# A change to a kernel

A Trainium2 kernel in raw Bass. Each change is traced through the code before it is run; then its result is given, and at the end why.

## The inputs

From the reference program:

~~~python
D_MODEL = 1024
BATCH = 1
SEQ = 512
DEPTH = 1
DA_HEADS = 8
DA_HEAD_DIM = 64
DA_V_DIM = 2 * DA_HEAD_DIM
DA_QK_WIDTH = DA_HEADS * 2 * DA_HEAD_DIM
DA_V_WIDTH = DA_HEADS * DA_V_DIM
DA_Q_BLOCK = 128
SSD_D_INNER = 2 * D_MODEL
SSD_HEAD_DIM = 64
SSD_HEADS = SSD_D_INNER // SSD_HEAD_DIM
SSD_GROUPS = 4
SSD_HEADS_PER_GROUP = SSD_HEADS // SSD_GROUPS
SSD_D_STATE = 128
SSD_BC_WIDTH = SSD_GROUPS * SSD_D_STATE
SSD_XBC_WIDTH = SSD_D_INNER + 2 * SSD_BC_WIDTH
SSD_CONV = 4
SSD_CHUNK = 256
DT_MIN = 0.001
DT_MAX = 0.1
N_BRANCHES = 2
IN_SPLITS = (DA_QK_WIDTH, DA_QK_WIDTH, DA_V_WIDTH, SSD_D_INNER, SSD_XBC_WIDTH, SSD_HEADS, N_BRANCHES * D_MODEL)
IN_WIDTH = sum(IN_SPLITS)
PEER_N_KEYS = 128
PEER_N_EXPERTS = PEER_N_KEYS * PEER_N_KEYS
PEER_HEADS = 8
PEER_TOPK = 16
PEER_QUERY_DIM = 256
PEER_HALF_DIM = PEER_QUERY_DIM // 2
PEER_TOKEN_BLOCK = 512
ALPHA = (2 * DEPTH) ** 0.25
BETA = (8 * DEPTH) ** -0.25
EPS = 1e-5
DEPTH_2 = 2
CHUNK = 64
N_MIXERS = 2
NEG = -1e30
def setup_inputs(seed=0):
    out = dict(first_inputs(seed))
    for name, value in second_inputs(seed + 1).items():
        if name != "x":
            out[name + "_2"] = value
    return out
def setup_inputs(seed=0):
    import zlib
    import numpy as np
    out = dict(_drawn_inputs(seed))
    spreads = {}
    factors = {'b_ada': 5.397,
     'conv_b': 8.0,
     'd_skip': 8.0,
     'ssd_norm_w': 6.539,
     'lambda_q1': 5.484,
     'lambda_k1': 8.0,
     'lambda_q2': 8.0,
     'lambda_k2': 8.0,
     'da_subln_w': 7.525,
     'rw_w2_2': 8.0,
     'rw_a0_2': 8.0,
     'rw_k_k_2': 8.0,
     'rw_k_a_2': 8.0,
     'rw_gn_w_2': 8.0,
     'rw_gn_b_2': 23.952,
     'ml_conv_b_2': 8.0,
     'ml_b_i_2': 64.0,
     'ml_hn_w_2': 8.0}
    for name, (base, spread) in spreads.items():
        noise = np.random.default_rng([zlib.crc32(name.encode()), seed]).standard_normal(out[name].shape)
        drawn = base * np.exp(spread * noise) if base else spread * noise
        out[name] = jnp.asarray(drawn.astype(out[name].dtype))
    for name, factor in factors.items():
        out[name] = (out[name] * factor).astype(out[name].dtype)
    return out
~~~

## The kernel

This version passes the check below. Parts that the changes do not touch are left out, as marked.

~~~python
from contextlib import ExitStack
import numpy as np
import concourse.bass as bass
from concourse import mybir
ALU = mybir.AluOpType
ACT = mybir.ActivationFunctionType
AX_X = mybir.AxisListType.X
F32 = mybir.dt.float32
F32R = mybir.dt.float32r
I32 = mybir.dt.int32
U32 = mybir.dt.uint32
P = 128
# ... lines 13 to 316 left out
    def add(n, *steps):
        order.extend((name, n, who) for name, who in steps)
# ... lines 319 to 372 left out
def branches_phase(nc, io, C, late):
# ... lines 374 to 379 left out
    with Phase(nc, "br") as ph:
# ... lines 381 to 433 left out
        with ph.block() as block:
# ... lines 435 to 670 left out
                def keep(name, n, dst, func=ACT.Copy, part=slice(None), **kw):
                    act.wait_ge(rounds, R.index[name, n] + 1)
                    nc.scalar.activation(dst, of(name, n)[:, part], func, **kw).then_inc(kept_s, 1)
# ... lines 674 to 826 left out
            def _(dve):
                link = Chain(dve, chain_s)
                tt, ts, stt = nc.vector.tensor_tensor, nc.vector.tensor_scalar, nc.vector.scalar_tensor_tensor
                def read(name, n):
                    dve.wait_ge(rounds, R.index[name, n] + 1)
                    return of(name, n)
                def kept(ins, name, n):
                    ins.then_inc(kept_v, 1)
                    dve.wait_ge(kept_v, R.place[name, n])
                def scale_and_max(p, qb):
                    n = (qb + 1) * P
                    for j in range(2):
                        kept(stt(out=probs(qb)[:, j], in0=C.dist[:, S - n:S], scalar=C.nslope[:, p:p + 1],
                                 in1=read(f"s{qb}{j}", p)[:, 0:n], op0=ALU.mult, op1=ALU.add), f"s{qb}{j}", p)
# ... lines 841 to 853 left out
                def keep_cb(g):
                    for sb in range(TB):
                        src, a = read(f"cb{sb}", g), CB_AT[sb]
# ... lines 857 to 883 left out
                def output_tile(t):
# ... lines 885 to 887 left out
                    kept(stt(out=x, in0=x, scalar=C.v("d_skip", t), in1=read("yp", t), op0=ALU.mult, op1=ALU.add),
# ... lines 889 to 902 left out
                def output_norm(p):
                    kept(stt(out=osb[:], in0=osb[:], scalar=C.subln[:], in1=read("ob", p), op0=ALU.mult, op1=ALU.mult),
                         "ob", p)
                def group_norm(g):
                    src = read("gb", g)
# ... lines 908 to 922 left out
                kept(ts(t0, read("dt", 0)[0:32], C.v("head_ssd", 0)[0:32], None, ALU.add), "dt", 0)
# ... lines 924 to 1219 left out
        x_high, x_low, w_high, w_low, projected, kept, squared, added, summed = (ph.sem(n) for n in (
            "x_high", "x_low", "w_high", "w_low", "projected", "kept", "squared", "added", "summed"))
# ... lines 1222 to 1285 left out
                def add(t):
                    dve.wait_ge(squared, t + 1)
                    if t >= 2:
                        dve.wait_ge(added, t - 1)
                    nc.vector.tensor_tensor(total[:], total[:], sq[:, t % 2], ALU.add).then_inc(added, 1)
# ... lines 1291 to 2237 left out
                def add(t):
                    dve.wait_ge(squared, t + 1)
                    if t >= 2:
                        dve.wait_ge(added, t - 1)
                    nc.vector.tensor_tensor(total, total, sq[:, t % 2], ALU.add).then_inc(added, 1)
# ... lines 2243 to 2290 left out
        (small_loaded, diff_s, small_mixed, small_done, mixed, x_high, x_low, freed, w_high, w_low, projected, kept) = (
            ph.sem(n) for n in ("small_loaded", "diff", "small_mixed", "small_done", "mixed", "x_high", "x_low", "freed",
                                "w_high", "w_low", "projected", "kept"))
# ... lines 2294 to 2409 left out
                product(nc, sacc[0:32, 3], ws[:, :, 256:288], small[2], KT).then_inc(small_done, 1)
                for t in range(TILES):
                    n, slot = t // KT, t % SLOTS
                    pe.wait_ge(w_low, t + 1)
                    if t >= BANKS:
                        pe.wait_ge(kept, t - BANKS + 1)
                    out = acc[:, t % BANKS]
                    for k in range(KT):
                        j = KT * n + k
                        if t % KT == 0:
                            pe.wait_ge(x_low, j + 1)
                        nc.tensor.matmul(out, wh[:, slot, k], xh[:, j % RING], start=(k == 0), stop=False)
                        nc.tensor.matmul(out, wh[:, slot, k], xl[:, j % RING], start=False, stop=False)
                        last = nc.tensor.matmul(out, wt[:, slot, k], xh[:, j % RING], start=False, stop=(k == KT - 1))
                        if t % KT == KT - 1 and k < KT - 1:
                            last.then_inc(freed, 1)
                    last.then_inc(projected, 1)
                    if t in COLUMNS_AFTER:
                        c = COLUMNS_AFTER[t]
                        pe.wait_ge(small_kept, 4)
                        pe.wait_ge(stepped, KT * (c + 1))
                        for m in range(4):
                            last = nc.tensor.matmul(mods[:, 4 * c + m:4 * c + m + 1],
                                                    part[:, c % ADA_PARTS, m * P:(m + 1) * P], C.ones[:, 0:1],
                                                    start=True, stop=True)
                        last.then_inc(columns_s, 1)
            @block.scalar
            def _(act):
                def w_highs(t):
                    if t >= TILES:
                        return
                    act.wait_ge(loaded[t % SLOTS], 16 * (t // SLOTS + 1))
                    if t >= SLOTS:
                        act.wait_ge(projected, t - SLOTS + 1)
                    nc.scalar.activation(wh[:, t % SLOTS], wf[:, t % SLOTS], ACT.Copy).then_inc(w_high, 1)
                def high(j):
                    act.wait_ge(mixed, j + 1)
                    if j >= RING:
                        n, k = divmod(j - RING, KT)
                        act.wait_ge(freed, (KT - 1) * n + k + 1) if k < KT - 1 else act.wait_ge(projected, KT * (n + 1))
                    nc.scalar.activation(xh[:, j % RING], stage[:, j % STAGE], ACT.Copy).then_inc(x_high, 1)
                rms_root(nc, C, small_n).then_inc(rooted, 1)
                act.wait_ge(inverted, 1)
                rms_expand(nc, small_n, row).then_inc(f_row, 1)
                for k in range(KT):
                    act.wait_ge(scaled, k + 1)
                    nc.scalar.activation(C.H[:, k], stage[:, k % STAGE], ACT.Identity, bias=C.m(1, 0, k)).then_inc(h_made, 1)
                    if k == 3:
                        w_highs(0)
                w_highs(1)
                act.wait_ge(small_done, 1)
                nc.scalar.activation(wl[:], sacc[0:64, 0], ACT.Tanh).then_inc(small_kept, 1)
                for j in range(KT):
                    high(j)
                act.wait_ge(small_done, 2)
                nc.scalar.activation(al[:], sacc[0:64, 1], ACT.Copy).then_inc(small_kept, 1)
                act.wait_ge(small_done, 4)
                nc.scalar.activation(gl[:], sacc[:, 2], ACT.Sigmoid).then_inc(small_kept, 1)
                nc.scalar.activation(gl2[:], sacc[0:32, 3], ACT.Sigmoid).then_inc(small_kept, 1)
                for t in range(TILES):
                    n, m = divmod(t, KT)
                    if m == KT - 1 and n < 2:
                        for k in range(RING - KT, KT):
                            high(KT * (n + 1) + k)
                    w_highs(t + SLOTS)
                    if t + SLOTS >= TILES:
                        act.wait_ge(projected, t + 1)
                    nc.scalar.activation(rkv[:, t], acc[:, t % BANKS], ACT.Copy).then_inc(kept, 1)
                    if m == 1 and n < 2:
                        for k in range(RING - KT):
                            high(KT * (n + 1) + k)
RW_PAIRS = KT
RW_BANKS = 6
RW_PAIRED = {"at", "x0", "akt", "x1", "x2", "x3", "x4", "x5", "q1", "q2", "q3", "q4", "q5", "m1", "arb", "ark", "p", "qm",
             "ht", "ft"}
def rwkv_order():
    order = []
    def add(j, *steps):
        order.extend((name, j, who) for name, who in steps)
    add(0, ("lw", "s"), ("la", "s"), ("lg", "s"), ("nk", "s"), ("nb", "v"))
# ... lines 2490 to 2514 stand in the diff
        if prv:
            add(i - 1, ("vb", "v"))
        add(i, ("ht", "v"), ("ft", "s"))
    add(RW_PAIRS - 1, ("mu", "v"), ("va", "s"), ("vb", "v"))
    return order
def rwkv_banks(order):
    first, owners, last, at = {}, {}, {}, 0
    for name, j, _ in order:
        size = 2 if name in RW_PAIRED else 1
        if at + size > RW_BANKS:
            at = 0
        held = range(at, at + size)
        first[name, j] = at
        owners[name, j] = sorted({last[b] for b in held if b in last})
        for b in held:
            last[b] = (name, j)
        at += size
    return first, owners
def rwkv_heads_phase(nc, io, C, rkv, wl, al, gl, gl2):
    R = Rounds(rwkv_order())
    FIRST, OWNERS = rwkv_banks(R.order)
    HALVES = (slice(0, 64), slice(64, 128))
    HALF = S // 2
    with Phase(nc, "rw") as ph:
        names = ("out_loaded", "masks", "rounds", "kept_s", "kept_v", "squared", "exps", "decays", "inv_k", "at_bt",
                 "kt_made", "bh_kh", "rt_made", "rk_made", "levels", "g_ready", "given", "y_within", "states", "chained", "y_ready",
                 "y_kept", "squares", "inv_v", "rows_k", "rows_v", "pair_done")
        (out_loaded, masks, rounds, kept_s, kept_v, squared, exps, decays, inv_k, at_bt, kt_made, bh_kh, rt_made,
         rk_made, levels, g_ready, given, y_within, states, chained, y_ready, y_kept, squares, inv_v, rows_k, rows_v, pair_done) = (
            ph.sem(n) for n in names)
        chain_s = ph.sem("chain")
        w2, a2, g2, g2b = lora_weights(C)
        T = {n: ph.sb(n, [P, 2, S]) for n in ("sgw", "a", "sq", "cum", "ce", "dc", "kk", "k2", "ka", "bt", "bon", "AT",
                                              "akt", "x", "y", "q", "bhm", "khm", "vtm", "ht")}
        SAME = {"kt": "sgw", "arb": "a", "rt": "cum", "at": "ce", "kh": "dc", "ark": "kk", "atm": "k2", "bh": "ka",
                "ft": "AT", "m1": "akt", "st": "akt", "p": "x", "qm": "q"}
        T.update({n: T[m] for n, m in SAME.items()})
        gate = ph.sb("gate", [P, 3, S])
        lev = ph.sb("lev", [P, 2, S])
        wc = ph.sb("wc", [P, 2, CHUNKS])
        norm, inv = ph.sb("norm", [P, 2, 2, 8]), ph.sb("inv", [P, 2, 2, 8])
        eps = ph.sb("eps", [P, 1])
        strict64, ident64 = ph.sb("strict64", [P, CHUNK]), ph.sb("ident64", [P, CHUNK])
        level64, lower64 = ph.sb("level64", [P, 6, CHUNK]), ph.sb("lower64", [P, CHUNK])
        bank = ph.ps("bank", [P, RW_BANKS, S])
        gy = ph.ps("gy", [P, 2, S])
        ybank = gy[:, :, HALF:S]
        BY_TIME = {"AT", "akt", "arb", "ark", "p", "qm"}
        BY_TIME_TURNED = {"x", "bhm", "khm", "vtm"}
        BY_HEAD_PARITY = {"q", "m1", "ht", "ft"}
        def buf(name, j):
            return T[name][:, j % 2]
        def chunked(x):
            return x.rearrange("p (c t) -> p c t", t=CHUNK)
        def halves(x):
            return x.rearrange("p (r n) -> p r n", r=2)
        def blocks(x):
            return x.rearrange("p (r m t) -> p r m t", r=2, t=CHUNK)
        def by_parity(x):
            return x.rearrange("p (m b t) -> p b m t", b=2, t=CHUNK)
        def rows_of(name, h, c):
            return c % 2 if name in BY_TIME or name in BY_TIME_TURNED else h
        def columns_of(name, h, c):
            if name in BY_TIME:
                at = h * HALF + (c // 2) * CHUNK
            elif name in BY_TIME_TURNED:
                at = (c // 2) * P + h * CHUNK
            elif name in BY_HEAD_PARITY:
                at = (c % 2) * HALF + (c // 2) * CHUNK
            else:
                at = c * CHUNK
            return slice(at, at + CHUNK)
        def piece(name, j, h, c):
            return T[name][HALVES[rows_of(name, h, c)], j % 2, columns_of(name, h, c)]
        def level_piece(n, h, c):
            return lev[HALVES[c % 2], n % 2, columns_of("AT", h, c)]
        def r_of(j):
            return rkv[:, j]
        def k_of(j):
            return rkv[:, 8 + j]
# ... lines 2595 to 2607 left out
        with ph.block() as block:
# ... lines 2609 to 2615 left out
            def _(pe):
# ... lines 2617 to 2665 left out
                def inputs_of_state(j, c):
                    for h in range(2):
                        out = gy[HALVES[h], c % 2, 0:CHUNK]
                        nc.tensor.matmul(out, piece("bhm", j, h, c), piece("qm", j, h, c), start=True, stop=False)
                        last = nc.tensor.matmul(out, piece("khm", j, h, c), piece("vtm", j, h, c), start=False,
# ... lines 2671 to 2690 left out
                def outputs_within(j):
                    result("ark", j)
                    pe.wait_ge(states, 7 * j + 7)
                    for c in range(CHUNKS):
                        at = (c // 2) * CHUNK
                        for h in range(2):
                            out = ybank[HALVES[h], c % 2, at:at + CHUNK]
                            nc.tensor.matmul(out, piece("qm", j, h, c), piece("arb", j, h, c), start=(c < 2), stop=False)
                            last = nc.tensor.matmul(out, piece("vtm", j, h, c), piece("ark", j, h, c), start=False,
# ... lines 2700 to 2737 left out
                for i in range(RW_PAIRS):
# ... lines 2739 to 2757 left out
                    turn("vtm", i, v_of(i))
                    turn_heads("atm", i, buf("at", i))
# ... lines 2760 to 2763 left out
                    result("vtm", i)
                    product_of("m1", i, "akt", "vtm")
# ... lines 2766 to 2792 left out
                    product_of("arb", i, "bt", "rt")
# ... lines 2794 to 2802 left out
                    product_of("ark", i, "kt", "rt")
# ... lines 2804 to 2807 left out
                    result("y5", i)
                    result("atm", i)
                    product_of("p", i, "y", "atm")
                    result("m1", i)
                    product_of("qm", i, "y", "m1")
                    if prv:
                        pe.wait_ge(rows_v, i)
                        turn("vb", i - 1, buf("bhm", i - 1))
                    result("p", i)
                    result("arb", i)
                    product_of("ht", i, "p", "arb")
                    result("bhm", i)
                    product_of("ft", i, "p", "bhm")
                    chain(i, 0)
                last_pair = RW_PAIRS - 1
                for c in range(1, CHUNKS - 1):
                    chain(last_pair, c)
                outputs_within(last_pair)
                outputs_before(last_pair)
                pe.wait_ge(y_kept, RW_PAIRS)
                block_sums("mu", last_pair, buf("y", last_pair))
                pe.wait_ge(squares, RW_PAIRS)
                head_sums("va", last_pair, buf("x", last_pair))
                pe.wait_ge(rows_v, RW_PAIRS)
                turn("vb", last_pair, buf("bhm", last_pair))
            @block.scalar
            def _(act):
                def keep(name, j, dst, func=ACT.Copy, part=None, **kw):
                    act.wait_ge(rounds, R.index[name, j] + 1)
                    src = of(name, j) if part is None else of(name, j)[:, part]
                    nc.scalar.activation(like(name, dst), src, func, **kw).then_inc(kept_s, 1)
                def square_keys(j):
                    nc.scalar.activation(buf("sq", j), k_of(j), ACT.Square, scale=C.v("k_k", j)).then_inc(squared, 1)
                def decay_rate(j):
                    keep("lw", j, buf("sgw", j), ACT.Sigmoid, bias=C.v("w0", j))
                def in_rate(j):
                    keep("la", j, buf("a", j), ACT.Sigmoid, bias=C.v("a0", j))
                def gates(j):
                    if j >= 3:
                        act.wait_ge(pair_done, j - 2)
                    keep("lg", j, gate[:, j % 3])
                def key_norms(j):
                    keep("nk", j, norm[:, 0, j % 2], ACT.Sqrt, part=slice(0, 8))
                def decay_exps(j):
                    act.wait_ge(decays, j + 1)
                    for dst, src in ((wc[:, j % 2], chunked(buf("cum", j))[:, :, CHUNK - 1]), (buf("ce", j), buf("ce", j)),
                                     (buf("dc", j), buf("dc", j))):
                        nc.scalar.activation(dst, src, ACT.Exp, scale=DECAY).then_inc(exps, 1)
                def total_exps(j):
                    cum = buf("cum", j)
                    nc.scalar.activation(buf("sgw", j), cum, ACT.Exp, scale=-DECAY).then_inc(exps, 1)
                    act.wait_ge(exps, 5 * j + 4)
                    nc.scalar.activation(cum, cum, ACT.Exp, scale=DECAY).then_inc(exps, 1)
                def keep_output(j):
                    act.wait_ge(y_ready, j + 1)
                    nc.scalar.activation(by_parity(buf("y", j)), blocks_of(ybank), ACT.Copy).then_inc(y_kept, 1)
                def square_outputs(j):
                    act.wait_ge(kept_v, R.place["mu", j])
                    nc.scalar.activation(buf("x", j), buf("y", j), ACT.Square).then_inc(squares, 1)
                def output_spread(j):
                    keep("va", j, norm[:, 1, j % 2], ACT.Sqrt, part=slice(0, 8), scale=1.0 / CHUNK, bias=eps[:])
                def expand(made, j, which, dst, done):
                    act.wait_ge(made, j + 1)
                    nc.scalar.activation(dst.rearrange("p (n d) -> p n d", d=CHUNK),
                                         inv[:, which, j % 2].unsqueeze(2).broadcast_to([P, 8, CHUNK]), ACT.Copy
                                         ).then_inc(done, 1)
                act.wait_ge(masks, 1)
                square_keys(0)
                decay_rate(0)
                in_rate(0)
                gates(0)
                key_norms(0)
                expand(inv_k, 0, 0, buf("ka", 0), rows_k)
                decay_exps(0)
                total_exps(0)
                for i in range(RW_PAIRS):
                    prv, nxt = i > 0, i + 1 < RW_PAIRS
                    keep("bhm", i, buf("bhm", i))
                    keep("khm", i, buf("khm", i))
                    keep("q1", i, buf("q", i))
                    keep("y0", i, buf("y", i))
                    keep("vtm", i, buf("vtm", i))
# ... lines 2890 to 2912 stand in the diff
                        square_outputs(i - 1)
                    if nxt:
# ... lines 2915 to 2921 stand in the diff
                        expand(inv_v, i - 1, 1, buf("bhm", i - 1), rows_v)
                    keep("p", i, buf("p", i))
                    keep("qm", i, buf("qm", i))
                    keep("ft", i, buf("ft", i))
                keep_output(RW_PAIRS - 1)
                square_outputs(RW_PAIRS - 1)
                output_spread(RW_PAIRS - 1)
                expand(inv_v, RW_PAIRS - 1, 1, buf("bhm", RW_PAIRS - 1), rows_v)
            @block.gpsimd
            def _(pool):
                for i in range(RW_PAIRS):
                    pool.wait_ge(kept_v, R.place["at", i])
                    for n in range(1, 6):
                        if n > 2:
                            pool.wait_ge(rounds, R.index[f"q{n - 2}", i] + 1)
                        nc.gpsimd.tensor_tensor(chunked(lev[:, n % 2]), chunked(buf("AT", i)), wide(level64[:, n]),
                                                ALU.mult).then_inc(levels, 1)
            @block.vector
            def _(dve):
                link = Chain(dve, chain_s)
                tt = nc.vector.tensor_tensor
                stt = nc.vector.scalar_tensor_tensor
                def read(name, j):
                    dve.wait_ge(rounds, R.index[name, j] + 1)
                    return of(name, j)
                def kept(ins, name, j):
                    ins.then_inc(kept_v, 1)
                    dve.wait_ge(kept_v, R.place[name, j])
                def masked(name, j, dst, mask):
                    kept(tt(blocks(buf(dst, j)), blocks_of(read(name, j)), wide_blocks(mask), ALU.mult), name, j)
                def first_inverse(j):
                    x = buf("x", j)
                    link(tt(by_parity(x), blocks_of(read("x0", j)), wide_blocks(lower64[:]), ALU.mult))
                    kept(tt(chunked(x), chunked(x), wide(ident64[:]), ALU.add), "x0", j)
# ... lines 2956 to 2961 stand in the diff
                    link(tt(buf("ce", j), buf("cum", j), buf("sgw", j), ALU.subtract))
                    cum = chunked(buf("cum", j))
                    tt(chunked(buf("dc", j)), cum[:, :, CHUNK - 1:CHUNK].broadcast_to([P, CHUNKS, CHUNK]), cum,
                       ALU.subtract).then_inc(decays, 1)
                def key_inverse(j):
                    dve.wait_ge(kept_s, R.place["nk", j])
                    link(nc.vector.tensor_scalar(norm[:, 0, j % 2], norm[:, 0, j % 2], 1e-12, None, ALU.max))
                    nc.vector.reciprocal(inv[:, 0, j % 2], norm[:, 0, j % 2]).then_inc(inv_k, 1)
                def weighted_keys(j):
                    dve.wait_ge(kept_s, R.place["la", j])
                    link(nc.vector.tensor_scalar(buf("k2", j), buf("a", j), -1.0, C.v("k_a", j), ALU.add, ALU.mult))
                    link(stt(out=buf("k2", j), in0=buf("k2", j), scalar=1.0, in1=k_of(j), op0=ALU.add, op1=ALU.mult))
                def unit_keys(j):
                    kept(stt(out=buf("kk", j), in0=k_of(j), scalar=C.v("k_k", j), in1=read("nb", j), op0=ALU.mult,
                             op1=ALU.mult), "nb", j)
                    link(tt(buf("ka", j), buf("kk", j), buf("a", j), ALU.mult))
                def first_factors(j):
                    dve.wait_ge(exps, 5 * j + 5)
                    stt(out=buf("at", j), in0=buf("kk", j), scalar=-1.0, in1=buf("ce", j), op0=ALU.mult, op1=ALU.mult)
                    tt(buf("bt", j), buf("ka", j), buf("sgw", j), ALU.mult).then_inc(at_bt, 1)
                def bonus_factors(j):
                    stt(out=buf("sq", j), in0=r_of(j), scalar=C.v("r_k", j), in1=buf("k2", j), op0=ALU.mult,
                        op1=ALU.mult).then_inc(rk_made, 1)
                def reading_factors(j):
                    dve.wait_ge(exps, 5 * j + 5)
                    tt(buf("rt", j), r_of(j), buf("cum", j), ALU.mult).then_inc(rt_made, 1)
                def key_factors(j):
                    tt(buf("kt", j), buf("k2", j), buf("sgw", j), ALU.mult).then_inc(kt_made, 1)
                def end_factors(j):
                    tt(buf("bh", j), buf("ka", j), buf("dc", j), ALU.mult)
                    tt(buf("kh", j), buf("k2", j), buf("dc", j), ALU.mult).then_inc(bh_kh, 1)
                def first_state(j):
                    dve.wait_ge(g_ready, j + 1)
                    nc.vector.tensor_copy(buf("st", j)[:, CHUNK:2 * CHUNK], gy[:, 0, 0:CHUNK]).then_inc(states, 1)
                def next_state(j, c):
                    dve.wait_ge(chained, 6 * j + c)
                    dve.wait_ge(states, 7 * j + c)
                    at = slice(c * CHUNK, (c + 1) * CHUNK)
                    stt(out=buf("st", j)[:, (c + 1) * CHUNK:(c + 2) * CHUNK], in0=buf("st", j)[:, at],
                        scalar=wc[:, j % 2, c:c + 1], in1=gy[:, c % 2, 0:CHUNK], op0=ALU.mult, op1=ALU.add).then_inc(states, 1)
                def center(j):
                    kept(stt(out=buf("y", j), in0=read("mu", j), scalar=-1.0 / CHUNK, in1=buf("y", j), op0=ALU.mult,
                             op1=ALU.add), "mu", j)
                def output_inverse(j):
                    dve.wait_ge(kept_s, R.place["va", j])
                    nc.vector.reciprocal(inv[:, 1, j % 2], norm[:, 1, j % 2]).then_inc(inv_v, 1)
                def output(j):
                    kept(stt(out=buf("y", j), in0=buf("y", j), scalar=C.v("gn_w", j), in1=read("vb", j), op0=ALU.mult,
                             op1=ALU.mult), "vb", j)
                    link(stt(out=buf("y", j), in0=buf("y", j), scalar=C.v("gn_b", j), in1=buf("bon", j), op0=ALU.add,
                             op1=ALU.add))
                    tt(r_of(j), buf("y", j), gate[:, j % 3], ALU.mult).then_inc(pair_done, 1)
                for r in HALVES:
                    link(nc.vector.tensor_copy(strict64[r], C.strict[r, r]))
                    link(nc.vector.tensor_copy(ident64[r], C.ident[r, r]))
                    link(nc.vector.tensor_copy(level64[r], C.level[r, :, r]))
                link(nc.vector.memset(lower64[:], 0.0))
                link(nc.vector.tensor_copy(lower64[:, 0:CHUNK:2], ident64[:, 1:CHUNK:2]))
                nc.vector.memset(eps[:], EPS_GN).then_inc(masks, 1)
                dve.wait_ge(masks, 1)
                decays_of(0)
                weighted_keys(0)
                key_inverse(0)
                unit_keys(0)
                first_factors(0)
                key_factors(0)
                bonus_factors(0)
                end_factors(0)
                for i in range(RW_PAIRS):
                    prv, nxt = i > 0, i + 1 < RW_PAIRS
                    if prv:
                        first_state(i - 1)
                    masked("at", i, "AT", strict64[:])
                    first_inverse(i)
                    if prv:
                        next_state(i - 1, 1)
                    masked("akt", i, "akt", strict64[:])
                    if prv:
                        next_state(i - 1, 2)
                    kept(tt(buf("bon", i), v_of(i), read("bo", i), ALU.mult), "bo", i)
# ... lines 3042 to 3059 stand in the diff
                        weighted_keys(i + 1)
                    masked("arb", i, "arb", C.keep64[:])
                    if nxt:
                        key_inverse(i + 1)
# ... lines 3064 to 3069 stand in the diff
                        unit_keys(i + 1)
                        first_factors(i + 1)
                    if prv:
                        output(i - 1)
                    if nxt:
                        key_factors(i + 1)
                        end_factors(i + 1)
                    kept(tt(blocks(buf("ht", i)), blocks_of(read("ht", i)), by_parity(buf("rt", i)), ALU.add), "ht", i)
                last_pair = RW_PAIRS - 1
                first_state(last_pair)
                for c in range(1, CHUNKS - 1):
                    next_state(last_pair, c)
                center(last_pair)
                output_inverse(last_pair)
                output(last_pair)
ML_PAIRS = 4
ML_TILES = 6 * ML_PAIRS
def mlstm_tiles():
    tiles = []
    for i in range(ML_PAIRS):
        tiles += [("q", i), ("k", i), ("v", 2 * i), ("v", 2 * i + 1), ("g", 2 * i), ("g", 2 * i + 1)]
    return tiles + [("y", t) for t in range(KT)]
def mlstm_rounds():
    order = [("nf", 0, "v"), ("gi", 0, "s"), ("gf", 0, "s")]
    def add(n, *steps):
        order.extend((name, n, who) for name, who in steps)
    for i in range(ML_PAIRS + 1):
        p, cur = i - 1, i < ML_PAIRS
        if cur:
            add(i, ("q", "s"))
        if p >= 0:
            add(2 * p, ("c0", "v"), ("c1", "v"), ("c2", "v"))
        if cur:
            add(i, ("k", "s"))
        if p >= 0:
            add(2 * p + 1, ("c0", "v"), ("c1", "v"), ("c2", "v"))
        if p >= 1:
            add(2 * p - 2, ("f", "v"))
            add(2 * p - 1, ("f", "v"))
        if cur:
            add(2 * i, ("v", "s"))
        if i == 0:
            add(0, ("gt", "s"))
        if p >= 0:
            add(2 * p, ("n", "s"), ("d", "v"))
        if cur:
            add(2 * i + 1, ("v", "s"))
            add(2 * i, ("vt", "s"))
        if p >= 0:
            add(2 * p + 1, ("n", "s"), ("d", "v"))
        if cur:
            add(2 * i, ("g", "s"))
            add(2 * i + 1, ("vt", "s"))
        if p >= 0:
            add(2 * p, ("s", "v"))
        if cur:
            add(2 * i + 1, ("g", "s"))
        if p >= 0:
            add(2 * p + 1, ("s", "v"))
    add(2 * ML_PAIRS - 2, ("f", "v"))
    add(2 * ML_PAIRS - 1, ("f", "v"))
    for t in range(KT):
        add(t, ("y", "v"))
    add(0, ("ss", "v"))
    return order
def mlstm_phase(nc, io, C):
    R = Rounds(mlstm_rounds())
    W = mlstm_tiles()
    BANKS, SLOTS = 8, 2
    PAIRS, LAST = ML_PAIRS, ML_PAIRS - 1
    HELD = 6
    SCORE_AT = [(0, 0, S), (1, 0, 384), (2, 0, 256), (1, 384, P)]
    with Phase(nc, "ml") as ph:
        loaded = C.early["ml"]
        names = ("gates_loaded", "x_high", "x_low", "w_high", "w_low", "rounds", "kept_s", "kept_v", "bias_ready",
                 "front", "logged", "rows_ready", "m_stored", "rows_loaded", "zeroed", "conv_done", "silu_done",
                 "shifted", "exp_done", "weighted", "squared", "var_ready", "rooted", "factor", "f_rows", "out_done",
                 "o_high", "o_low", "n_rooted", "n_inverted", "f_row", "scaled", "x_squared", "added", "presummed")
        (gates_loaded, x_high, x_low, w_high, w_low, rounds, kept_s, kept_v, bias_ready, front, logged, rows_ready,
         m_stored, rows_loaded, zeroed, conv_done, silu_done, shifted, exp_done, weighted, squared, var_ready, rooted,
         factor, f_rows, out_done, o_high, o_low, n_rooted, n_inverted, f_row, scaled, x_squared, added, presummed) = (ph.sem(n) for n in names)
# ... lines 3151 to 3178 left out
        def buf(h):
            return h % 4
        with ph.block() as block:
# ... lines 3182 to 3361 left out
                def keep(name, n, dst, func=ACT.Copy):
                    act.wait_ge(rounds, R.index[name, n] + 1)
                    nc.scalar.activation(dst, of(name, n), func).then_inc(kept_s, 1)
# ... lines 3365 to 3480 left out
            def _(dve):
                link = Chain(dve, chain_s)
                tt, ts, stt = nc.vector.tensor_tensor, nc.vector.tensor_scalar, nc.vector.scalar_tensor_tensor
                def read(name, n):
                    dve.wait_ge(rounds, R.index[name, n] + 1)
                    return of(name, n)
                def kept(ins, name, n):
                    ins.then_inc(kept_v, 1)
                    dve.wait_ge(kept_v, R.place[name, n])
# ... lines 3490 to 3500 left out
                def weights(h):
# ... lines 3502 to 3507 left out
                    def weigh(sb):
                        n, at, width = SCORE_AT[sb]
                        return stt(out=parts[sb], in0=parts[sb], scalar=0.125, in1=read(f"c{n}", h)[:, at:at + width],
# ... lines 3511 to 3525 left out
                def combine(h):
                    r = h % 2
                    d = read("d", h)[:, 0:TB]
# ... lines 3529 to 3533 left out
                def variance(h):
                    r = h % 2
                    kept(tt(var[:, r], var[:, r], read("s", h)[:, 0:TB], ALU.mult), "s", h)
# ... lines 3537 to 3543 left out
                def output(h):
                    x = num[:, h % 2]
                    kept(stt(out=x, in0=x, scalar=C.v("hn_w", h), in1=read("f", h), op0=ALU.mult, op1=ALU.mult), "f", h)
# ... lines 3547 to 3557 left out
                def add(n):
                    dve.wait_ge(x_squared, n + 1)
                    if n >= 2:
                        dve.wait_ge(added, n - 1)
                    tt(total, total, sq[:, n % 2], ALU.add).then_inc(added, 1)
                dve.wait_ge(n_rooted, 1)
                nc.vector.reciprocal(small[:, 1], small[:, 0]).then_inc(n_inverted, 1)
                for kk in range(KT):
                    stt(out=tmp[:, kk % 4], in0=C.X[:, kk], scalar=C.m(2, 1, kk), in1=read("nf", 0), op0=ALU.mult,
# ... lines 3567 to 3618 left out
                for n in range(KT):
                    x = C.X[:, n]
                    kept(stt(out=x, in0=read("y", n), scalar=C.mod[:, COL + n:COL + n + 1], in1=x, op0=ALU.mult,
# ... lines 3622 to 3624 left out
                nc.vector.tensor_copy(C.ssq[:], read("ss", 0)[:, 0:TB])
# ... lines 3626 to 3678 left out
        self.keep, self.keep64, self.strict = sb("keep", [P, P]), sb("keep64", [P, 64]), sb("strict", [P, P])
# ... lines 3680 to 3705 left out
def layouts(i):
# ... lines 3707 to 3727 left out
    parts = {
# ... lines 3729 to 3732 left out
        "lam": np.concatenate([pad(i[f"lambda_{n}"]) for n in ("q1", "k1", "q2", "k2")], axis=1),
# ... lines 3734 to 3781 left out
~~~

## The check

Each version is built for the chip and then run in the instruction-level simulator with its race detector on. The run must end, and the outputs must be finite and agree with the reference within bounds. A version can fail by a data race, a semaphore race, a deadlock, NaN or inf, wrong values, a read of memory that it has not written, or a refusal by the build. The simulator fills memory that was never written with NaN and refuses most reads of bytes that still belong to an earlier tile.

## Change 1, to the kernel above

~~~diff
--- before.py
+++ after.py
@@ -2490,25 +2490,25 @@
     for i in range(RW_PAIRS):
         prv, nxt = i > 0, i + 1 < RW_PAIRS
         add(i, ("at", "v"), ("x0", "v"), ("akt", "v"), ("bhm", "s"), ("khm", "s"), ("bo", "v"), ("q1", "s"), ("y0", "s"),
-            ("vtm", "s"), ("atm", "s"), ("x1", "v"), ("m1", "s"), ("q2", "s"), ("y1", "s"))
+            ("vtm", "s"), ("atm", "s"), ("x1", "v"), ("m1", "s"), ("q2", "s"), ("y1", "v"))
         if nxt:
             add(i + 1, ("lw", "s"))
         add(i, ("x2", "v"))
-        add(i, ("q3", "s"), ("y2", "s"))
+        add(i, ("q3", "s"), ("y2", "v"))
         if nxt:
             add(i + 1, ("lg", "s"))
         add(i, ("x3", "v"))
         if nxt:
             add(i + 1, ("la", "s"))
-        add(i, ("q4", "s"), ("y3", "s"), ("x4", "v"))
+        add(i, ("q4", "s"), ("y3", "v"), ("x4", "v"))
         if prv:
             add(i - 1, ("mu", "v"))
-        add(i, ("arb", "v"), ("q5", "s"), ("y4", "s"))
+        add(i, ("arb", "v"), ("q5", "s"), ("y4", "v"))
         if nxt:
             add(i + 1, ("nk", "s"))
         if prv:
             add(i - 1, ("va", "s"))
-        add(i, ("x5", "v"), ("ark", "v"), ("y5", "s"))
+        add(i, ("x5", "v"), ("ark", "v"), ("y5", "v"))
         if nxt:
             add(i + 1, ("nb", "v"))
         add(i, ("p", "s"), ("qm", "s"))
@@ -2890,23 +2890,19 @@
                     keep("atm", i, buf("atm", i))
                     keep("m1", i, buf("m1", i))
                     keep("q2", i, buf("q", i))
-                    keep("y1", i, buf("y", i))
                     if nxt:
                         square_keys(i + 1)
                         decay_rate(i + 1)
                     keep("q3", i, buf("q", i))
-                    keep("y2", i, buf("y", i))
                     if nxt:
                         gates(i + 1)
                         in_rate(i + 1)
                     keep("q4", i, buf("q", i))
-                    keep("y3", i, buf("y", i))
                     if prv:
                         keep_output(i - 1)
                     if nxt:
                         decay_exps(i + 1)
                     keep("q5", i, buf("q", i))
-                    keep("y4", i, buf("y", i))
                     if nxt:
                         total_exps(i + 1)
                     if prv:
@@ -2915,7 +2911,6 @@
                         key_norms(i + 1)
                     if prv:
                         output_spread(i - 1)
-                    keep("y5", i, buf("y", i))
                     if nxt:
                         expand(inv_k, i + 1, 0, buf("ka", i + 1), rows_k)
                     if prv:
@@ -2956,6 +2951,8 @@
                 def grown(name, j):
                     x = by_parity(buf("x", j))
                     kept(tt(x, x, blocks_of(read(name, j)), ALU.add), name, j)
+                def turned_back(name, j):
+                    kept(nc.vector.tensor_copy(buf("y", j), read(name, j)), name, j)
                 def decays_of(j):
                     dve.wait_ge(kept_s, R.place["lw", j])
                     link(nc.vector.tensor_tensor_scan(buf("cum", j), C.carry[:], buf("sgw", j), 0.0, ALU.mult, ALU.add))
@@ -3042,18 +3039,22 @@
                     if prv:
                         next_state(i - 1, 3)
                     grown("x1", i)
+                    turned_back("y1", i)
                     if prv:
                         next_state(i - 1, 4)
                     reading_factors(i)
                     if prv:
                         next_state(i - 1, 5)
                     grown("x2", i)
+                    turned_back("y2", i)
                     if prv:
                         next_state(i - 1, 6)
                     if nxt:
                         decays_of(i + 1)
                     grown("x3", i)
+                    turned_back("y3", i)
                     grown("x4", i)
+                    turned_back("y4", i)
                     if prv:
                         center(i - 1)
                     if nxt:
@@ -3064,6 +3065,7 @@
                     if prv:
                         output_inverse(i - 1)
                     grown("x5", i)
+                    turned_back("y5", i)
                     masked("ark", i, "ark", C.keep64[:])
                     if nxt:
                         bonus_factors(i + 1)
~~~

### Trace

1. Hunks in order.
 - `rwkv_order`: y1 to y5 change owner from "s" to "v". Their positions in the list stay.
 - Scalar loop: the five `keep("y1".."y5")` calls are gone, and with them their `rounds` waits and `kept_s` increments. `keep("y0")` stays.
 - New vector helper `turned_back`: a `tensor_copy` from the PSUM round into `buf("y", j)`, wrapped in `kept`, so `kept_v` +1 and a wait.
 - Vector loop: `turned_back` after each of `grown("x1")` to `grown("x5")`.

2. Operands of the new copy. The source is one PSUM bank read through `read(name, j)`. The destination is T["y"] in SBUF, [P, S]. The scalar call had the same destination behind `like(name, dst)`, whose body is left out. The y rounds are not in `RW_PAIRED`, so each takes one bank, [P, 512] fp32. VectorE may read PSUM at any dtype and there is only one PSUM input. The instruction is legal on its face.

3. Does the removal on the scalar side leave stale `kept_s` counts? The waits there use `R.place`, which is derived from the order list. Removing five "s" entries and five scalar increments keeps the two in step, as long as the remaining scalar sequence keeps the list's order. For i = 0 that sequence is bhm, khm, q1, y0, vtm, atm, m1, q2, lw(1), q3, lg(1), la(1), q4, q5, nk(1), p, qm, ft. The list has the same "s" sequence. `kept_s` stays consistent.

4. The same question for `kept_v`. The helper is
 `ins.then_inc(kept_v, 1)` then `dve.wait_ge(kept_v, R.place[name, j])`.
 The wait is on the vector queue itself, and every visible increment of `kept_v` in this phase comes from that queue. The body of `Rounds` is left out. The use fixes its meaning, though: the wait after each increment must equal the number of "v" rounds up to and including this one. Nothing is left over in the passing kernel, whose vector program order nb, at, x0, akt, bo, x1, x2, x3, x4, mu, arb, x5, ark, nb, vb, ht is exactly the list's "v" order. So the vector program must now also match the list with the y rounds inserted.

5. New list, "v" entries, first trip (i = 0, no prv), numbered from 1: nb(0)=1, at=2, x0=3, akt=4, bo=5, x1=6, y1=7, x2=8, y2=9, x3=10, y3=11, x4=12, arb=13, y4=14, x5=15, ark=16, y5=17, nb(1)=18, ht=19.

6. Vector program, first trip. `unit_keys(0)` brings `kept_v` to 1. `masked("at")` gives 2. `first_inverse` has one `link` and one `kept`, giving 3. akt gives 4 and bo 5. `grown("x1")` gives 6 and waits for 6. `turned_back("y1")` gives 7 and waits for 7. x2 gives 8, y2 gives 9, x3 gives 10, y3 gives 11 and x4 gives 12. Up to here every wait equals the count.

7. Could an earlier wait stall, for instance `read("y1", 0)`? The list puts m1 and q2 between x1 and y1, both kept by the scalar engine, which does not need a later vector step for them: `keep("m1")` and `keep("q2")` come before `decay_rate(1)`. `reading_factors(0)` now follows y1. Its product rt is first used by arb, much later in the order. For y2, only lw(1), x2 and q3 stand between. For y3, la(1) and q4 precede it, and the scalar program issues both without waiting on vector work after y3. The tensor engine's lines for these products are left out, but nothing printed stops these steps.

8. Next on the vector queue: `grown("x4", 0)`, then `turned_back("y4", 0)`, then `weighted_keys(1)`, then `masked("arb", 0, ...)`. The list has x4, arb, q5, y4. So the program does y4 before arb, while the list numbers arb 13 and y4 14.

9. Does `read("y4", 0)` itself pass? It waits for the tensor engine's round y4, which follows arb and q5 on that queue. Running `rwkv_banks` by hand: lw 0, la 1, lg 2, nk 3, nb 4, at 0-1, x0 2-3, akt 4-5, bhm 0, khm 1, bo 2, q1 3-4, y0 5, vtm 0, atm 1, x1 2-3, m1 4-5, q2 0-1, y1 2, lw(1) 3, x2 4-5, q3 0-1, y2 2, lg(1) 3, x3 4-5, la(1) 0, q4 1-2, y3 3, x4 4-5, arb 0-1, q5 2-3, y4 4. The owners of arb's banks are la(1) and q4, of q5's q4 and y3, and of y4's bank x4. All are released before y4, so the bank reuse needs no drain of arb. The read can pass.

10. The copy completes and `kept_v` becomes 13. Then `dve.wait_ge(kept_v, 14)`. The missing increment is arb's, and `masked("arb", 0, ...)` sits behind this wait on the same in-order queue. No other engine increments `kept_v`. The wait is never met. Had the read instead not passed, the vector queue would be stuck one instruction earlier, with the same result.

11. Does the rest drain? x5 takes banks 0-1, owned by arb, so the tensor engine needs arb released; it is not. The scalar engine then stays on `nk(1)` or later rounds, and GpSimd waits on `R.place["at", 1]`. All engines end blocked.

12. Could the premature count let some consumer read early first, as a race? At the value 13, a waiter for arb (place 13) would be released although arb's masked result was never written to T["a"]. Its first consumer is the `ht` product: `result("arb", i)` follows `result("p", i)`, and before both comes `result("y5", i)`, which would need 17. That value is never reached. The release of arb's banks to x5 is nearer: x5's owner wait for 13 would be satisfied by y4's increment, so the step-11 remark needs correcting. No vector read of arb is ever issued, since the queue is stopped, so no conflicting pair meets there. The tensor engine then proceeds until `result("y5", 0)` or the earlier operand waits on x5 and y4, at 14 or more, and stops.

13. Remaining places. At i = 0, `turned_back("y5")` stands before `masked("ark")` while the list has ark 16, y5 17: the same inversion. With prv true, y4 would be behind both mu and arb in the list, missing two increments. Neither is reached.

14. Weighing: the vector engine waits for 14 with only 13 increments possible, in the first pair and independently of the schedule. The y1 to y3 insertions agree with the list; y4 and y5 do not. No race certain to come first was found. The forecast is a hang at `turned_back("y4", 0)`. The one residual doubt is the unseen body of `Rounds`.

Verdict before the run: it deadlocks (chance of passing: 3 in 100).

### Result

The version deadlocked.

~~~text
DeadlockException: Deadlock detected!
simulate(): machine quiescent with 29 timeline(s) still parked — deadlock:
  core 0 I-21156: parked on SemWait { wait: SyncWait { sync_type: semaphore, id: 160, ant_name: Some("rw_rounds"), wait_mode: sem_ge_imm, wait_value: Some(257), wait_reg: None }, receive_overhead_ns: 0 }
  core 0 I-21527: parked on SemWait { wait: SyncWait { sync_type: semaphore, id: 158, ant_name: Some("rw_kept_v"), wait_mode: sem_ge_imm, wait_value: Some(14), wait_reg: None }, receive_overhead_ns: 12 }
  core 0 I-25963: parked on SemWait { wait: SyncWait { sync_type: semaphore, id: 154, ant_name: Some("rw_inv_k"), wait_mode: sem_ge_imm, wait_value: Some(2), wait_reg: None }, receive_overhead_ns: 8 }
[cut]
~~~

## Trying a fix

Steps 8 to 10 found this fault: I-21527 is parked on `rw_kept_v` for 14, the place of `y4`, behind the skipped `arb` with place 13. Step 13 names the same inversion at `y5`. The repair here puts both copies behind their masked rounds; the message is cut after three timelines.

~~~diff
--- before.py
+++ after.py
@@ -3055,5 +3055,4 @@
                     turned_back("y3", i)
                     grown("x4", i)
-                    turned_back("y4", i)
                     if prv:
                         center(i - 1)
@@ -3061,4 +3060,5 @@
                         weighted_keys(i + 1)
                     masked("arb", i, "arb", C.keep64[:])
+                    turned_back("y4", i)
                     if nxt:
                         key_inverse(i + 1)
@@ -3066,6 +3066,6 @@
                         output_inverse(i - 1)
                     grown("x5", i)
+                    masked("ark", i, "ark", C.keep64[:])
                     turned_back("y5", i)
-                    masked("ark", i, "ark", C.keep64[:])
                     if nxt:
                         bonus_factors(i + 1)
~~~

The vector program now runs x4, mu, arb, y4, x5, ark, y5, the order of the list, so each `kept` wait equals its count, also with `prv` true. Both copies precede the waits for `nk` and `nb` of the next pair. The remaining risk lies in the left-out tensor lines: from the second pair on, a `chain` step placed before `y1` could need `next_state(i - 1, 4)`, which now follows that copy. That ordering, and the unseen body of `like`, leave moderate doubt. Chance of passing: 77 in 100.

The patched version passed the check.

The run confirms the order of both copies and that no `chain` step needed `next_state(i - 1, 4)` ahead of y1's copy, a doubt that rested on left-out lines; nothing was run on a chip. It is a cure: all five y rounds stay with the vector engine. Given up is only the chance to copy y4 before `center`, `weighted_keys` and arb, and y5 before ark. The try's sentence that both copies precede the waits for `nk` and `nb` holds for y4 alone: y5's copy follows `key_inverse(i + 1)`, which waits for `nk`, and precedes only the wait for `nb`. This agrees with the list, where `nk` stands between y4 and y5. No run tested the y5 move alone, and no other printed inversion remains.

## Why change 1 failed

The rule comes from `kept`: it increments `kept_v` once and then waits on its own queue for `R.place[name, j]`, the round's place among the "v" entries of the list. The vector program must therefore follow the list's order. Before the change it did, because y4 and y5 were counted in `kept_s` by the scalar program, which kept its own "s" order.

A chip would be harmed too (not run): the semaphore cannot reach the awaited count, and an unsatisfiable wait is a hang in the Trainium skill's "Debugging Trainium Hangs".

The trace in hindsight. The cause was reached; steps 5, 8 and 10 decided it. Step 11 is false in "The scalar engine then stays on `nk(1)` or later rounds": the message parks a wait on `rw_inv_k` 2, which is `expand(inv_k, 1, ...)` after `keep("nk", 1, ...)`. Its "it is not", on arb's release, is also wrong as to x5's wait, since `kept_v` does reach 13; step 12 corrects that. The scalar engine being past `keep("nk", 1, ...)`, whose round follows y4 in the list, bears out step 9: y4's read could pass. The failing wait for 14 and the pass of the patched version bear out the reading of `Rounds` whose body step 14 left in doubt. Step 13's inversion of ark and y5 was never reached in the failing run, and the patched version removes it.

To carry over. When rounds change owner in an order list that also numbers a shared semaphore, list the new owner's entries in order and match them one by one with that engine's program, including rounds that keep their old place, such as arb and ark.
